# A change to a kernel

A Trainium2 kernel in raw Bass. Each change is traced through the code before it is run; then its result is given, and at the end why.

## The inputs

From the reference program:

~~~python
D_MODEL = 1024
BATCH = 1
SEQ = 256
DEPTH = 2
D_FF = 2816
N_EVEN = (DEPTH + 1) // 2
N_ODD = DEPTH // 2
N_ADA = 9
EPS = 1e-6
NEG_INF = -1e30
Q_BLOCK = 128
CONV_WIDTH = 512
CONV_GROUPS = 8
CONV_TAPS = 3
MLA_HEADS = 8
MLA_NOPE = 64
MLA_ROPE = 32
MLA_V = 64
Q_LORA = 256
KV_LORA = 128
ROPE_THETA = 10000.0
HY_IN = 3 * CONV_WIDTH + Q_LORA + KV_LORA + MLA_ROPE
HY_MIX = CONV_WIDTH + MLA_HEADS * MLA_V
NSA_HEADS = 16
NSA_KV_HEADS = 2
NSA_GROUP = NSA_HEADS // NSA_KV_HEADS
NSA_DK = 64
CMP_BLOCK = 32
CMP_STRIDE = 16
CMP_HID = 128
SLC_BLOCK = 64
N_SEL = 8
WINDOW = 512
FORCE_SCORE = 1e4
NSA_KV_W = 2 * NSA_KV_HEADS * NSA_DK
NSA_IN = NSA_HEADS * NSA_DK + 3 * NSA_KV_W + 3 * NSA_HEADS
N_MIXERS = 2
CONV_WIDTH_2 = 31
N_HEADS = 8
HEAD_DIM = 64
QK_WIDTH = N_HEADS * 2 * HEAD_DIM
V_WIDTH = N_HEADS * 2 * HEAD_DIM
RMS_EPS = 1e-6
SUBLN_EPS = 1e-5
LN_EPS = 1e-5
N_CONV_LAYERS = (DEPTH + 1) // 2
N_ATTN_LAYERS = DEPTH // 2
_drawn_inputs = setup_inputs
def setup_inputs(seed=0):
    out = dict(first_inputs(seed))
    for name, value in second_inputs(seed + 1).items():
        if name != "x":
            out[name + "_2"] = value
    return out
def setup_inputs(seed=0):
    import zlib
    import numpy as np
    out = dict(_drawn_inputs(seed))
    spreads = {}
    factors = {'norm_g': 3.615,
     'hy_q_norm': 8.0,
     'hy_kv_norm': 8.0,
     'nsa_cmp_pe': 21.264,
     'nsa_gate_b': 23.262,
     'attn_lambda_q1_2': 6.694,
     'attn_lambda_q2_2': 3.944,
     'conv_b_pw1_2': 2.667,
     'conv_ln_b_2': 2.809}
    for name, (base, spread) in spreads.items():
        noise = np.random.default_rng([zlib.crc32(name.encode()), seed]).standard_normal(out[name].shape)
        drawn = base * np.exp(spread * noise) if base else spread * noise
        out[name] = __import__('jax').numpy.asarray(drawn.astype(out[name].dtype))
    for name, factor in factors.items():
        out[name] = (out[name] * factor).astype(out[name].dtype)
    return out
~~~

## The kernel

This version passes the check below. Parts that the changes do not touch are left out, as marked.

~~~python
import math
from contextlib import ExitStack
from itertools import groupby
import numpy as np
import concourse.bass as bass
from concourse import mybir
F32 = mybir.dt.float32
F32R = mybir.dt.float32r
BF16 = mybir.dt.bfloat16
I32 = mybir.dt.int32
ALU = mybir.AluOpType
ACT = mybir.ActivationFunctionType
AXX = mybir.AxisListType.X
P = 128
T = 256
TT = T // P
D = 1024
KD = D // P
FF = 2816
STEP = 2 * P
NSTEP = FF // STEP
# ... lines 22 to 36 left out
    at = 0
# ... lines 38 to 49 left out
NCMP = (T - 32) // 16 + 1
# ... lines 51 to 66 left out
    def take(self, name, n=1):
        v = self.get(name, 0)
        self[name] = v + n
        return v
def program(nc, x_in, pos_in, vec_in, con_in, ada_in, stream_in, out):
    ctx = ExitStack()
    with ctx:
        def sb(name, shape, dt=F32):
            return ctx.enter_context(nc.sbuf_tensor(name, shape, dt))
        def ps(name, shape):
            return ctx.enter_context(nc.psum_tensor(name, shape, F32))
        def sem(name):
            return ctx.enter_context(nc.semaphore(name))
# ... lines 80 to 85 left out
        hf = sb("hf", [P, KD, T])
        h_hi = sb("h_hi", [P, KD, T], F32R)
        h_lo = sb("h_lo", [P, KD, T], F32R)
        silu = sb("silu", [P, 2 * T])
        gf = sb("gf", [P, 2 * T])
        g_hi = sb("g_hi", [P, 2 * T], F32R)
        g_lo = sb("g_lo", [P, 2 * T], F32R)
        z_hi = sb("z_hi", [P, 2 * T], F32R)
# ... lines 94 to 96 left out
        var = sb("var", [P, 8])
# ... lines 98 to 103 left out
        eps_ = sb("eps", [P, 2])
        ident = sb("ident", [P, P])
# ... lines 106 to 113 left out
        small = sb("small", [P, 208])
        hid = sb("hid", [P, 2 * NCMP])
        hid4 = sb("hid4", [P, 2, 4 * NCMP])
        qT = sb("qT", [P, KD, T])
        kT = sb("kT", [P, KD, T])
        vt = sb("vt", [P, TT, D])
        ot = sb("ot", [P, TT, D])
        pr = sb("pr", [P, 3, 2 * T])
        pT = sb("pT", [P, 2, 2 * T])
        nmax = sb("nmax", [P, 4, 4])
        sums = sb("sums", [P, 3, 8])
# ... lines 125 to 130 stand in the diff
        N = ps("N", [P, 512])
        x_loaded = sem("x_loaded")
# ... lines 133 to 146 left out
        x_new = sem("x_new")
# ... lines 148 to 155 left out
        h_ready = sem("h_ready")
# ... lines 157 to 167 left out
        read_act = sem("read_act")
        read_dve = sem("read_dve")
# ... lines 170 to 177 left out
        p_ready = sem("p_ready")
        t_ready = sem("t_ready")
        pt_ready = sem("pt_ready")
        pv_done = sem("pv_done")
        o_read = sem("o_read")
        sqrt_ready = sem("sqrt_ready")
        yg_ready = sem("yg_ready")
# ... lines 185 to 190 stand in the diff
        blk_ready = sem("blk_ready")
        cmp_hi = sem("cmp_hi")
        cmp_in = sem("cmp_in")
# ... lines 194 to 199 stand in the diff
        dw_done = sem("dw_done")
# ... lines 201 to 206 left out
        def v(name, i=0, n=1, rows=slice(None)):
            at = VEC[name][0] + i
            return vec[rows, at:at + n]
# ... lines 210 to 212 left out
        def mm3(out_, w_hi, w_lo, r_hi, r_lo, start, stop, **kw):
            nc.tensor.matmul(out_, w_hi, r_hi, start=start, stop=False, **kw)
            nc.tensor.matmul(out_, w_hi, r_lo, start=False, stop=False, **kw)
            return nc.tensor.matmul(out_, w_lo, r_hi, start=False, stop=stop, **kw)
# ... lines 217 to 245 left out
        def ada_chunks(buf):
# ... lines 247 to 249 left out
            return [t[:, 2 * k:2 * k + 2, :].rearrange("p a b -> p (a b)") for t in
# ... lines 251 to 258 stand in the diff
            return Y[:, 2 * b:2 * b + 2, :].rearrange("p k t -> p (k t)") if b < 2 else AB[:, 0, :]
        def turn_bank(G):
            return Y[:, 4 + 2 * (G % 2):6 + 2 * (G % 2), :].rearrange("p k t -> p (k t)")
        def out_bank(bt):
            return M if bt % 2 == 0 else N
# ... lines 264 to 266 left out
        cos_, sin_ = ot[:, 1, 512:768], ot[:, 1, 768:1024]
# ... lines 268 to 275 stand in the diff
            gs = []
# ... lines 277 to 312 left out
        def diff_groups():
            gs = []
            for pair in range(4):
                for t in range(TT):
                    for h in (2 * pair, 2 * pair + 1):
                        gs.append(dict(
# ... lines 319 to 327 stand in the diff
        DEFERRED = (6, 8, 9, 11)
# ... lines 329 to 331 left out
        def y_bank(b):
            return Y[:, 2 * b:2 * b + 2, :].rearrange("p k t -> p (k t)")
# ... lines 334 to 351 left out
            def next_slab():
                j = c.take("slab")
                load(j % 3, j, j // 3)
# ... lines 355 to 418 left out
        def _(pe):
            c = Count()
            def slab():
                j = c.take("slab")
                pe.wait_ge(lo_done[j % 3], j // 3 + 1)
                return hi[j % 3], lo[j % 3], used[j % 3]
# ... lines 425 to 578 left out
            def result(*readers):
                o = c.take("res")
                old = c.setdefault("hist", [])
                if o >= 2:
                    for s_, n_ in old[o - 2]:
                        pe.wait_ge(s_, n_)
                old.append([r if isinstance(r, tuple) else (READERS[r], c.take("read_" + r) + 1) for r in readers])
                return AB[:, o % 2, :]
            def halves(bank):
                return [bank[:, 0:T], bank[:, T:2 * T]]
            def all_read():
                pe.wait_ge(read_act, c["read_a"])
                pe.wait_ge(read_dve, c["read_d"])
# ... lines 592 to 601 left out
            def tokens(outs, n):
                w_hi, w_lo, done = slab()
                for t in range(TT):
                    for k in range(KD):
                        mm = mm3(outs[t], h_hi[:, k, t * P:(t + 1) * P], h_lo[:, k, t * P:(t + 1) * P],
                                 w_hi[:, k * 2 * P:k * 2 * P + n], w_lo[:, k * 2 * P:k * 2 * P + n],
                                 k == 0, k == KD - 1)
                return mm.then_inc(done, 1)
# ... lines 610 to 623 left out
            def attention(groups, lead, beside=None):
                g0 = c.take("grp", len(groups))
                b0 = c.take("batch", groups[-1]["batch"] + 1)
                def scores(g):
# ... lines 628 to 644 left out
                    for u, (q_ap, k_ap, bias) in enumerate(gr["units"]):
                        out_ = score_bank(g, lead)[:, u * gr["room"]:u * gr["room"] + gr["nk"]]
                        nc.tensor.matmul(out_, q_ap, k_ap, start=True, stop=not bias)
                        for i, (b_at, l_ap, r_ap) in enumerate(bias):
                            mm = nc.tensor.matmul(out_[:, b_at:b_at + r_ap.shape[-1]], l_ap, r_ap, start=False,
                                                  stop=(i == len(bias) - 1))
# ... lines 651 to 657 stand in the diff
                        w = gr["heads"] * gr["room"]
# ... lines 659 to 665 stand in the diff
                                                     ident[:, :])
                            n += 1
                    mm.then_inc(t_ready, 1)
                def values(g):
                    G, gr = g0 + g, groups[g]
                    pe.wait_ge(pt_ready, G + 1)
                    if "values" in gr:
                        done, count = values_read[gr["values"]]
                        pe.wait_ge(done, count)
                    bt = b0 + gr["batch"]
                    if bt >= 2:
                        pe.wait_ge(o_read, bt - 1)
# ... lines 678 to 695 left out
            def hybrid():
# ... lines 697 to 724 left out
                for t in range(TT):
# ... lines 726 to 728 left out
                    mm.then_inc(res_ready if t == 0 else done, 1)
# ... lines 730 to 732 left out
                attention(mla_groups(), LEAD["mla"], {0: conv_slab("c"), 1: conv_slab("y"), 2: conv_slab("y")})
                pe.wait_ge(o_read, c["batch"])
# ... lines 735 to 796 stand in the diff
                out_product()
# ... lines 798 to 857 left out
                def queries(pair):
                    return lambda: (feature_half(0), feature_half(1))
                def keys(pair):
                    return lambda: feature_half(0)
                def keys_then_values(pair):
                    def run():
                        feature_half(1)
                        keys_read[pair] = c["read_a"]
                        token_half(0)
                    return run
                def values(pair):
                    def run():
                        token_half(1)
                        values_read[pair] = (read_act, c["read_a"])
# ... lines 872 to 875 left out
                attention(diff_groups(), LEAD["diff"], beside)
# ... lines 877 to 915 left out
        def _(act):
            c = Count()
            def link(ins):
                act_n = c.take("link") + 1
                ins.then_inc(act_link, 1)
                act.wait_ge(act_link, act_n)
# ... lines 922 to 926 left out
            def next_slab():
                if c.get("ahead", 0):
                    c["ahead"] -= 1
                else:
                    j = c.take("slab")
                    split(j % 3, j // 3)
# ... lines 933 to 1040 left out
            def ready(j):
                j += c["base"]
                act.wait_ge(used[j % 3], j // 3 + 1)
            def passing(n=1):
                act.wait_ge(res_ready, c.take("passing", n) + n)
            def halves(bank):
                return [bank[:, 0:T], bank[:, T:2 * T]]
            def bank():
                return AB[:, c.take("res") % 2, :]
            def read(ins):
                c.take("read_a")
# ... lines 1052 to 1062 stand in the diff
                    if "new" in gr:
# ... lines 1064 to 1069 stand in the diff
                        to_sums = sums[:, bt % 3, :]
                    for u in range(gr.get("heads", len(gr["units"]))):
                        at = u * gr["room"]
                        ins = nc.scalar.activation(
                            pr[:, G % 3, at:at + gr["nk"]], score_bank(s_, lead)[:, at:at + gr["nk"]], ACT.Exp,
                            bias=nmax[:, G % 4, u:u + 1], accum_out=to_sums[:, gr["sums"] + u:gr["sums"] + u + 1])
# ... lines 1076 to 1084 stand in the diff
                        scale = 1.0 if gain_ is None else gain_
                        nc.scalar.activation(h_hi[:, k, :], halves(bk)[cc], ACT.Copy, scale=scale
                                             ).then_inc(hh_ready, 1)
            def hybrid():
# ... lines 1089 to 1092 left out
                for n, (to, k1) in enumerate(((0, 2), (2, 1))):
# ... lines 1094 to 1096 left out
                    act.wait_ge(read_act, c["read_a"])
# ... lines 1098 to 1130 left out
                attention(mla_groups(), LEAD["mla"], {0: lambda: copy_u(3, 7), 1: next_slab, 2: next_slab, 3: next_slab})
# ... lines 1132 to 1135 left out
                for k in range(4):
                    nc.scalar.activation(h_hi[:, k, :], hf[:, 4 + k, :], ACT.Copy).then_inc(hh_ready, 1)
# ... lines 1138 to 1142 left out
            def nsa():
                start_mixer()
                for _ in range(3):
# ... lines 1146 to 1206 stand in the diff
            def conformer():
                start_mixer()
# ... lines 1209 to 1232 left out
            def diff():
# ... lines 1234 to 1236 left out
                def queries(pair):
                    ready(3 * pair)
                    read(nc.scalar.activation(qT[:, 2 * pair:2 * pair + 2, :].rearrange("p k t -> p (k t)"), bank(),
                                              ACT.Copy, scale=0.125))
                    next_slab()
                def keys(pair):
                    ready(3 * pair + 1)
                    b3 = bank().rearrange("p (h t) -> p h t", h=2)
                    h = 2 * pair
                    nc.scalar.activation(kz[0:64, h:h + 2, 0, :], b3[0:64, :, :], ACT.Copy)
                    read(nc.scalar.activation(kz[64:128, h:h + 2, 1, :], b3[64:128, :, :], ACT.Copy))
                    next_slab()
# ... lines 1249 to 1256 left out
                act.wait_ge(kt_zeroed, 2)
                queries(0)
                keys(0)
                values(0)
# ... lines 1261 to 1270 stand in the diff
                next_slab()
# ... lines 1272 to 1278 left out
        def _(dve):
            c = Count()
            def link(ins):
                n = c.take("link") + 1
                ins.then_inc(dve_link, 1)
                dve.wait_ge(dve_link, n)
# ... lines 1285 to 1288 left out
            def next_slab():
                if c.get("ahead", 0):
                    c["ahead"] -= 1
                else:
                    j = c.take("slab")
                    split(j % 3, j // 3)
# ... lines 1295 to 1589 left out
            def ready(j):
                j += c["base"]
                dve.wait_ge(used[j % 3], j // 3 + 1)
            def passing(n=1):
                dve.wait_ge(res_ready, c.take("passing", n) + n)
            def bank():
                return AB[:, c.take("res") % 2, :]
            def halves(bank_):
                return [bank_[:, 0:T], bank_[:, T:2 * T]]
# ... lines 1599 to 1604 stand in the diff
                b0 = c.take("batch", groups[-1]["batch"] + 1)
                for s_ in range(n + lead + 2):
                    if s_ < n:
                        G, gr = g0 + s_, groups[s_]
                        nu = gr.get("heads", len(gr["units"]))
                        dve.wait_ge(s_ready, G + 1)
# ... lines 1611 to 1616 stand in the diff
                        G, gr = g0 + s_ - lead, groups[s_ - lead]
                        dve.wait_ge(t_ready, G + 1)
                        if G >= 2:
                            dve.wait_ge(pv_done, G - 1)
# ... lines 1621 to 1637 stand in the diff
                        if gain_ is None:
                            ins = nc.vector.tensor_tensor(h_lo[:, k, :], halves(bk)[cc], h_hi[:, k, :].bitcast(F32),
# ... lines 1640 to 1643 left out
                        ins.then_inc(h_ready, 1)
            def hybrid():
# ... lines 1646 to 1708 left out
                def batch(t, bt):
                    reciprocals(bt, 8)
                    nc.vector.tensor_tensor(ot[:, t, 0:512].rearrange("p (h n) -> p h n", h=8),
                                            out_bank(bt)[:, :].rearrange("p (h n) -> p h n", h=8),
                                            rec[:, 0:8].unsqueeze(2).to_broadcast([P, 8, 64]), ALU.mult
                                            ).then_inc(o_read, 1)
                def gate_b(m, j):
                    def run():
                        ready(j)
                        y = hf[:, 4 + 2 * m:6 + 2 * m, :].rearrange("p k t -> p (k t)")
                        nc.vector.tensor_tensor(y, bank(), y, ALU.mult).then_inc(yc_done, 1)
                        next_slab()
# ... lines 1721 to 1723 left out
                attention(mla_groups(), LEAD["mla"], batch, {0: lambda: conv(3), 1: gate_b(0, 8), 2: gate_b(1, 9), 3: last})
                hh0 = c.take("hh", KD)
                c.take("h", KD)
                for k in range(4):
                    dve.wait_ge(hh_ready, hh0 + k + 1)
                    nc.vector.tensor_tensor(h_lo[:, k, :], hf[:, 4 + k, :], h_hi[:, k, :].bitcast(F32), ALU.subtract
                                            ).then_inc(h_ready, 1)
# ... lines 1731 to 1733 left out
            def nsa():
# ... lines 1735 to 1737 left out
                nc.vector.memset(kt3[64:128, :, 0, :], 0.0).then_inc(kt_zeroed, 1)
                nc.vector.tensor_reduce(head_of, ident[0:4 * NCMP, 0:4 * NCMP].rearrange("p (u n) -> p u n", u=4), AXX,
                                        ALU.add).then_inc(dve_link, 1)
                of_heads = c.take("link") + 1
# ... lines 1742 to 1748 stand in the diff
                    for half in range(2):
                        at = kv * 32 + half * 16
                        pe_ = vec[:, VEC["pe"][0] + at:VEC["pe"][0] + at + 16:2].unsqueeze(2).to_broadcast([P, 8, NCMP])
                        for g in range(2):
                            ins = nc.vector.tensor_tensor(to[:, g, 8 * half:8 * half + 8, :],
# ... lines 1754 to 1788 stand in the diff
                            bk[0:4 * NCMP, g * 64:(g + 1) * 64].unsqueeze(1).to_broadcast([4 * NCMP, 4, 64]),
# ... lines 1790 to 1796 stand in the diff
                    t, second = divmod(rest, 2)
                    if second:
                        w, at, to = 256, 8, silu
# ... lines 1800 to 1809 left out
                    nc.vector.tensor_tensor(to[:, 0:w].rearrange("p (h n) -> p h n", h=nh),
                                            out_bank(bt)[:, 0:w].rearrange("p (h n) -> p h n", h=nh),
                                            rec[:, at:at + nh].unsqueeze(2).to_broadcast([P, nh, 64]), ALU.mult
                                            ).then_inc(o_read, 1)
                    dve.wait_ge(o_read, bt + 1)
                    o = ot[:, t, 256 * j:256 * j + 256]
                    if second:
                        nc.vector.tensor_tensor(o, o, silu[:, 0:256], ALU.add).then_inc(nsa_ot, 1)
                        dve.wait_ge(nsa_ot, b_ // 2 + 1)
# ... lines 1819 to 1832 stand in the diff
                start_mixer()
# ... lines 1834 to 1875 left out
                for k in range(KD):
                    dve.wait_ge(hh_ready, hh0 + k + 1)
                    nc.vector.tensor_tensor(h_lo[:, k, :], kT[:, k, :], h_hi[:, k, :].bitcast(F32), ALU.subtract
                                            ).then_inc(h_ready, 1)
                next_slab()
                ahead()
            def diff():
                start_mixer()
                nc.vector.memset(kz[0:64, :, 1, :], 0.0)
                nc.vector.memset(kz[64:128, :, 0, :], 0.0).then_inc(kt_zeroed, 1)
                nc.vector.tensor_tensor(small[:, 4:6], v("lam", 0, 2), v("lam", 2, 2), ALU.mult).then_inc(lam_in, 1)
# ... lines 1887 to 1890 left out
                dve.wait_ge(lam_exp, 1)
# ... lines 1892 to 1919 stand in the diff
                c.take("h", KD)
                beside = {s_: next_slab for s_ in (0, 1, 3, 4, 5, 7, 8, 9, 11)}
                beside.update({12: lambda: (next_slab(), turn_pair(0)), 13: lambda: turn_pair(1)})
                attention(diff_groups(), LEAD["diff"], batch, beside)
# ... lines 1924 to 2006 left out
    parts = {
        "c": chunks_(i["c"]), "ada_b": chunks_(i["ada_b"]), "norm_g": chunks_(i["norm_g"]),
        "final_g": chunks_(i["final_g"]), "hy_conv": chunks_(i["hy_conv_w"]), "q_norm": chunks_(i["hy_q_norm"]),
        "kv_norm": chunks_(i["hy_kv_norm"]), "pe": pe, "ffn_pre": chunks_(i["ffn_norm_pre_2"]),
        "ffn_post": chunks_(i["ffn_norm_post_2"]), "mix_pre": chunks_(i["mix_norm_pre_2"]),
        "mix_post": chunks_(i["mix_norm_post_2"]), "b_pw1": chunks_(i["conv_b_pw1_2"]),
# ... lines 2013 to 2017 left out
    for name, (_, n) in VEC.items():
# ... lines 2019 to 2042 left out
~~~

## The check

Each version is built for the chip and then run in the instruction-level simulator with its race detector on. The run must end, and the outputs must be finite and agree with the reference within bounds. A version can fail by a data race, a semaphore race, a deadlock, NaN or inf, wrong values, a read of memory that it has not written, or a refusal by the build. The simulator fills memory that was never written with NaN and refuses most reads of bytes that still belong to an earlier tile.

## Change 1, to the kernel above

~~~diff
--- before.py
+++ after.py
@@ -125,6 +125,8 @@
         nsums = sb("nsums", [P, 2, 12])
         rec = sb("rec", [P, 12])
         gates = sb("gates", [P, TT, 48])
+        head_sq = sb("head_sq", [P, 2, 4])
+        ratio = sb("ratio", [P, 2, 2])
         Y = ps("Y", [P, KD, T])
         AB = ps("AB", [P, 2, 512])
         M = ps("M", [P, 512])
@@ -185,6 +187,7 @@
         acc_ready = sem("acc_ready")
         up_scaled = sem("up_scaled")
         ot_ready = sem("ot_ready")
+        maps_ready = sem("maps_ready")
         nsa_ot = sem("nsa_ot")
         turned = sem("turned")
         cmp_copied = sem("cmp_copied")
@@ -194,6 +197,8 @@
         hid_ready = sem("hid_ready")
         kt_zeroed = sem("kt_zeroed")
         gate_in = sem("gate_in")
+        gate_copied = sem("gate_copied")
+        gate_turned = sem("gate_turned")
         gate_ready = sem("gate_ready")
         diag_ready = sem("diag_ready")
         dw_part = sem("dw_part")
@@ -251,8 +256,8 @@
                     (kT[:, :, :], vt[:, :, :].rearrange("p a (b t) -> p (a b) t", t=T)) for k in range(KD // 2)]
         def first_bank(q):
             return [y_bank(2), AB[:, 0, :], AB[:, 1, :], y_bank(3)][q]
-        LEAD = {"mla": 1, "nsa": 1, "diff": 1}
-        NSA_SLABS = [4, 5, 6, 7, 8, 9, 10, 11, 0, 1, 2, 3, 12, 13, 14, 15]
+        LEAD = {"mla": 1, "nsa": 2, "diff": 1}
+        NSA_SLABS = [4, 5, 6, 10, 7, 9, 0, 11, 8, 1, 2, 3, 12, 13, 14, 15]
         DIFF_SLABS = [4 * part + j for j in range(4) for part in range(3)] + [12, 13, 14, 15]
         def score_bank(g, lead):
             b = g % (lead + 1)
@@ -268,8 +273,10 @@
         blocks = [hf[:, 2 * kv:2 * kv + 2, :].rearrange("p k t -> p (k t)")[:, 0:32 * NCMP] for kv in range(2)]
         kcz = small[:, 8:8 + 4 * NCMP].rearrange("p (m n) -> p m n", m=2)
         vblk = [hf[0:4 * NCMP, 6 + g, :] for g in range(2)]
+        gate_rows = vt[0:48, 0, 512:768]
         head_of = small[0:4 * NCMP, 72:76]
         TAPS = 31
+        diff_sums = sums[:, :, :].rearrange("p a b -> p (a b)")[:, 0:16].rearrange("p (s u) -> p s u", s=4)
         taps_dve = [DVE_TAPS] * (KD - 2) + [15, 15]
         diag = [a.rearrange("p t (n m) -> p (t n) m", m=P) for a in (vt, ot)]
         def mla_groups():
@@ -319,9 +326,8 @@
                             units=[(qT[:, h, t * P:(t + 1) * P], kz[:, h, m, :],
                                     [(0, slope_b[:, h, :], dist_b[:, t, :])]) for m in range(2)],
                             nk=T, room=T, tiles=TT, batch=2 * pair + t, sums=(h % 2) * 2,
-                            keys=pair, values=pair,
-                            pv=[(((h % 2) * 2 + m) * P, [vt[:, j, h * P:(h + 1) * P] for j in range(TT)])
-                                for m in range(2)]))
+                            keys=pair, values=pair, maps=1,
+                            pv=[((h % 2) * P, [vt[:, j, h * P:(h + 1) * P] for j in range(TT)])]))
             return gs
         def step_slots(j):
             return [((j + r) % 3, (j + r) // 3 - 1) for r in range(3)]
@@ -651,7 +657,10 @@
                     mm.then_inc(s_ready, 1)
                 def transposes(g):
                     G, gr = g0 + g, groups[g]
-                    pe.wait_ge(p_ready, G + 1)
+                    if "maps" in gr:
+                        pe.wait_ge(maps_ready, g + 1)
+                    else:
+                        pe.wait_ge(p_ready, G + 1)
                     if G >= 2:
                         pe.wait_ge(pt_ready, G - 1)
                     if gr.get("flat"):
@@ -659,7 +668,7 @@
                         nc.tensor.transpose(turn_bank(G)[0:w, 0:P], pr[:, G % 3, 0:w], ident[:, :]).then_inc(t_ready, 1)
                         return
                     n = 0
-                    for u in range(len(gr["units"])):
+                    for u in range(gr.get("maps", len(gr["units"]))):
                         for t in range(gr["tiles"]):
                             at = u * gr["room"] + t * P
                             mm = nc.tensor.transpose(turn_bank(G)[:, n * P:(n + 1) * P], pr[:, G % 3, at:at + P],
@@ -735,62 +744,89 @@
                 turn(4)
                 out_product()
             def nsa():
-                by_chunk([result("m"), result("m")])
-                for j in (2, 3):
-                    features(halves(result("a")))
-                tokens(halves(result("d")), 2 * P)
-                bank = result("g")
-                tokens([bank[:, 0:48], bank[:, 48:96]], 48)
-                all_read()
-                for kv in range(2):
+                by_chunk([y_bank(0), y_bank(1)])
+                features(halves(result("a")))
+                def parts(w, outs, which):
+                    w_hi, w_lo, done = w
+                    for i in which:
+                        cc, k = divmod(i, KD)
+                        at = k * 2 * P + cc * P
+                        mm = mm3(outs[cc], w_hi[:, at:at + P], w_lo[:, at:at + P], h_hi[:, k, :], h_lo[:, k, :],
+                                 k == 0, k == KD - 1)
+                        if i == 2 * KD - 1:
+                            mm.then_inc(done, 1)
+                def compressed(kv, between):
                     w_hi, w_lo, done = slab()
                     pe.wait_ge(cmp_in, kv + 1)
-                    bank = result("h")
+                    out_ = (M, N)[kv][:, 0:2 * NCMP]
                     th, tl = ((g_hi, g_lo), (z_hi, z_lo))[kv]
                     for j in range(16):
-                        mm = mm3(bank[:, 0:2 * NCMP], w_hi[:, j * P:(j + 1) * P], w_lo[:, j * P:(j + 1) * P],
+                        mm = mm3(out_, w_hi[:, j * P:(j + 1) * P], w_lo[:, j * P:(j + 1) * P],
                                  th[:, j * 2 * NCMP:(j + 1) * 2 * NCMP], tl[:, j * 2 * NCMP:(j + 1) * 2 * NCMP],
                                  j == 0, j == 15)
-                    mm.then_inc(done, 1)
-                features(halves(result("a")))
+                        if j == 15:
+                            mm.then_inc(done, 1)
+                        between(j)
+                held = {}
+                def window_keys(j):
+                    if j == 3:
+                        held["w"], held["outs"] = slab(), halves(result("a"))
+                    if j >= 3:
+                        parts(held["w"], held["outs"], range(3 * (j - 3) // 2, 3 * (j - 2) // 2) if j < 13 else
+                              range(15, 16) if j == 13 else ())
+                compressed(0, window_keys)
+                w_hi, w_lo, done = slab()
+                for k in range(KD):
+                    at = k * 2 * P
+                    mm = mm3(y_bank(2)[0:48, 0:T], w_hi[:, at:at + 48], w_lo[:, at:at + 48], h_hi[:, k, :], h_lo[:, k, :],
+                             k == 0, k == KD - 1)
+                mm.then_inc(done, 1)
+                held["w"], held["outs"] = slab(), halves(result("a"))
                 keys_read["q", 0] = c["read_a"]
+                parts(held["w"], held["outs"], range(KD))
+                pe.wait_ge(gate_copied, 1)
+                for t in range(TT):
+                    mm = nc.tensor.transpose(y_bank(3)[:, t * 48:(t + 1) * 48], gate_rows[:, t * P:(t + 1) * P],
+                                             ident[0:48, 0:48])
+                mm.then_inc(gate_turned, 1)
+                compressed(1, lambda j: parts(held["w"], held["outs"], [KD + j // 2] if j % 2 else ()))
+                tokens(halves(result("d")), 2 * P)
+                all_but_queries = c["read_d"]
                 pe.wait_ge(hid_ready, 2)
-                bank = result("a")
-                nc.tensor.matmul(bank[:, 0:2 * NCMP], v("cmp_w2k", 0, 128), hid[:, :], start=True, stop=True
+                c.take("read_a")
+                nc.tensor.matmul(M[:, 64:64 + 2 * NCMP], v("cmp_w2k", 0, 128), hid[:, :], start=True, stop=True
                                  ).then_inc(res_ready, 1)
                 keys_read["cmp", 0] = c["read_a"]
-                bank = result("d")
+                c.take("read_d")
                 for g in range(2):
-                    mm = nc.tensor.matmul(bank[0:4 * NCMP, g * 64:(g + 1) * 64], hid4[:, g, :], v("cmp_w2v", 0, 64),
-                                          start=True, stop=True)
+                    mm = nc.tensor.matmul(N[0:4 * NCMP, P + g * 64:P + (g + 1) * 64], hid4[:, g, :],
+                                          v("cmp_w2v", 0, 64), start=True, stop=True)
                 mm.then_inc(res_ready, 1)
                 values_read["cmp", 0] = (read_dve, c["read_d"])
+                pe.wait_ge(read_dve, all_but_queries)
+                pe.wait_ge(gate_in, 1)
                 held = {}
+                single = [(read_dve, all_but_queries)]
+                def only(reader):
+                    pe.wait_ge(*single[-1])
+                    single.append(reader)
+                    return AB[:, 1, :]
                 def query_part(j, part):
-                    def run():
-                        if part == 0:
-                            held["slab"], held["outs"] = slab(), halves(result("a"))
-                            keys_read["q", j] = c["read_a"]
-                        w_hi, w_lo, done = held["slab"]
-                        cc, k0 = part // 2, KD // 2 * (part % 2)
-                        for k in range(k0, k0 + KD // 2):
-                            at = k * 2 * P + cc * P
-                            mm = mm3(held["outs"][cc], w_hi[:, at:at + P], w_lo[:, at:at + P], h_hi[:, k, :],
-                                     h_lo[:, k, :], k == 0, k == KD - 1)
-                        if part == 3:
-                            mm.then_inc(done, 1)
-                    return run
+                    if part == 0:
+                        held["w"], held["outs"] = slab(), halves(only((read_act, c.take("read_a") + 1)))
+                        keys_read["q", j] = c["read_a"]
+                    parts(held["w"], held["outs"], (2 * part, 2 * part + 1))
                 def turn_pair(pair):
                     pe.wait_ge(nsa_ot, 2 * pair + 2)
-                    bank = result((h_ready, c["h"] + 2 * pair + 2))
+                    bank = only((h_ready, c["h"] + 2 * pair + 2))
                     for cc in range(2):
                         for t in range(TT):
                             at = (2 * pair + cc) * P
                             mm = nc.tensor.transpose(bank[:, cc * T + t * P:cc * T + (t + 1) * P],
                                                      ot[:, t, at:at + P], ident[:, :])
                     mm.then_inc(turned, 1)
-                beside = {8 * (j - 1) + s_: query_part(j, part) for j in range(1, 4)
-                          for part, s_ in enumerate((1, 2, 4, 5))}
+                beside = {8 * (j - 1) + s_: (lambda j=j, some=some: [query_part(j, part) for part in some])
+                          for j in range(1, 4) for s_, some in enumerate(((0,), (1,), (2,), (3,), (4,), (5, 6), (7,)))}
                 beside.update({25: lambda: turn_pair(0), 27: lambda: turn_pair(1), 30: lambda: turn_pair(2)})
                 attention(nsa_groups(), LEAD["nsa"], beside)
                 turn_pair(3)
@@ -1052,11 +1088,14 @@
                 ins.then_inc(read_act, 1)
             def operand():
                 return c.take("hh", KD)
-            def attention(groups, lead, beside=None):
+            def attention(groups, lead, beside=None, evict=None):
                 g0 = c.take("grp", len(groups))
                 b0 = c.take("batch", groups[-1]["batch"] + 1)
                 for s_, gr in enumerate(groups):
                     G, bt = g0 + s_, b0 + gr["batch"]
+                    if evict and s_ >= lead + 2 and groups[s_ - lead - 1]["batch"] != groups[s_ - lead - 2]["batch"]:
+                        act.wait_ge(pv_done, G - lead - 1)
+                        evict(groups[s_ - lead - 2]["batch"], b0)
                     act.wait_ge(m_ready, G + 1)
                     if G >= 3:
                         act.wait_ge(t_ready, G - 2)
@@ -1064,6 +1103,10 @@
                         if gr["new"] and gr["sums"] == 4 and gr["batch"] >= 4:
                             act.wait_ge(o_read, bt - 3)
                         to_sums = nsums[:, gr["batch"] // 2 % 2, :]
+                    elif "maps" in gr:
+                        if gr["batch"] >= 4:
+                            act.wait_ge(ot_ready, gr["batch"] // 2 - 1)
+                        to_sums = diff_sums[:, gr["batch"] % 4, :]
                     else:
                         if gr["sums"] == 0 and bt >= 3:
                             act.wait_ge(o_read, bt - 2)
@@ -1076,9 +1119,13 @@
                     ins.then_inc(p_ready, 1)
                     if beside and s_ in beside:
                         beside[s_]()
-            def turn(n_chunks, gain_=None, first=0):
+                for g in range(len(groups) - lead - 2, len(groups)):
+                    if evict and (g == len(groups) - 1 or groups[g + 1]["batch"] != groups[g]["batch"]):
+                        act.wait_ge(pv_done, g0 + g + 1)
+                        evict(groups[g]["batch"], b0)
+            def turn(n_chunks, gain_=None, first=0, own=None):
                 for m in range(n_chunks // 2):
-                    bk = bank()
+                    bk = bank() if own is None else own
                     act.wait_ge(turned, c.take("turned") + 1)
                     for cc in range(2):
                         k = first + 2 * m + cc
@@ -1146,61 +1193,62 @@
                     next_slab()
                 for kv in range(2):
                     ready(kv)
-                    bk = bank()
                     to = (silu, gf)[kv]
-                    b3, t3 = (a.rearrange("p (g t) -> p g t", g=2) for a in (bk, to[:, :]))
+                    b3, t3 = (a.rearrange("p (g t) -> p g t", g=2) for a in (y_bank(kv), to[:, :]))
                     nc.scalar.activation(t3[0:64, :, :], b3[0:64, :, :], ACT.Copy)
                     nc.scalar.activation(t3[64:128, :, 0:T - 1], b3[64:128, :, 1:T], ACT.Copy
                                          ).then_inc(cmp_copied, 1)
                     next_slab()
-                act.wait_ge(kt_zeroed, 1)
-                for n in range(2):
-                    ready(2 + n)
+                    act.wait_ge(blk_ready, kv + 1)
+                    nc.scalar.activation((g_hi, z_hi)[kv][:, 0:32 * NCMP], blocks[kv], ACT.Copy).then_inc(cmp_hi, 1)
+                def keys(n, j):
+                    ready(j)
                     bk = bank()
                     k3 = kT[:, 4 * n:4 * n + 4, :].rearrange("p (g m) t -> p g m t", g=2)
                     b3 = bk.rearrange("p (g t) -> p g t", g=2)
                     nc.scalar.activation(k3[0:64, :, 0, :], b3[0:64, :, :], ACT.Copy)
                     read(nc.scalar.activation(k3[64:128, :, 1, :], b3[64:128, :, :], ACT.Copy))
-                    next_slab()
-                    act.wait_ge(blk_ready, n + 1)
-                    nc.scalar.activation((g_hi, z_hi)[n][:, 0:32 * NCMP], blocks[n], ACT.Copy).then_inc(cmp_hi, 1)
-                c.take("res", 2)
+                act.wait_ge(kt_zeroed, 1)
+                keys(0, 2)
+                next_slab()
+                ready(3)
+                nc.scalar.activation(hid[:, :], M[:, 0:2 * NCMP], ACT.Silu).then_inc(hid_ready, 1)
+                next_slab()
+                keys(1, 4)
+                next_slab()
+                ready(5)
+                nc.scalar.activation(gate_rows, y_bank(2)[0:48, 0:T], ACT.Copy).then_inc(gate_copied, 1)
                 next_slab()
                 act.wait_ge(gate_in, 1)
                 nc.scalar.activation(gates[:, :, :], gates[:, :, :], ACT.Sigmoid).then_inc(gate_ready, 1)
-                next_slab()
-                for kv in range(2):
-                    ready(6 + kv)
-                    bk = bank()
-                    if kv == 0:
-                        ins = nc.scalar.activation(hid[:, :], bk[:, 0:2 * NCMP], ACT.Silu)
-                    else:
-                        for g in range(2):
-                            ins = nc.scalar.activation(
-                                hid4[:, g, :].rearrange("p (u n) -> p u n", u=4),
-                                bk[:, g:g + 2 * (NCMP - 1) + 1:2].unsqueeze(1).to_broadcast([P, 4, NCMP]), ACT.Silu)
-                    ins.then_inc(hid_ready, 1)
-                    next_slab()
-                def queries(j):
-                    ready(8 + j)
-                    read(nc.scalar.activation(qT[:, 2 * j:2 * j + 2, :].rearrange("p k t -> p (k t)"), bank(), ACT.Copy,
+                ready(7)
+                for g in range(2):
+                    ins = nc.scalar.activation(
+                        hid4[:, g, :].rearrange("p (u n) -> p u n", u=4),
+                        N[:, g:g + 2 * (NCMP - 1) + 1:2].unsqueeze(1).to_broadcast([P, 4, NCMP]), ACT.Silu)
+                ins.then_inc(hid_ready, 1)
+                def queries(j, bk):
+                    ready((6, 9, 10, 11)[j])
+                    read(nc.scalar.activation(qT[:, 2 * j:2 * j + 2, :].rearrange("p k t -> p (k t)"), bk, ACT.Copy,
                                               scale=0.125))
-                queries(0)
+                queries(0, bank())
+                c.take("res")
+                next_slab()
+                nc.scalar.activation(eps_[:, 1:2], eps_[:, 0:1], ACT.Exp)
+                next_slab()
                 passing()
-                bk = bank()
-                nc.scalar.activation(kcz[0:64, 0, :], bk[0:64, 0:2 * NCMP], ACT.Copy)
-                read(nc.scalar.activation(kcz[64:128, 1, :], bk[64:128, 0:2 * NCMP], ACT.Copy))
+                nc.scalar.activation(kcz[0:64, 0, :], M[0:64, 64:64 + 2 * NCMP], ACT.Copy)
+                read(nc.scalar.activation(kcz[64:128, 1, :], M[64:128, 64:64 + 2 * NCMP], ACT.Copy))
                 c.take("passing")
-                c.take("res")
-                next_slab()
                 operand()
                 def turn_pair(pair):
-                    turn(2, first=2 * pair)
-                beside = {8 * (j - 1) + 6: (lambda j=j: queries(j)) for j in range(1, 4)}
-                beside.update({8 * (j - 1) + 7: next_slab for j in range(1, 4)})
+                    turn(2, first=2 * pair, own=AB[:, 1, :])
+                beside = {8 * (j - 1) + 6: (lambda j=j: queries(j, AB[:, 1, :])) for j in range(1, 4)}
+                beside.update({9: next_slab, 17: next_slab})
                 beside.update({25: lambda: turn_pair(0), 27: lambda: turn_pair(1), 30: lambda: turn_pair(2)})
                 attention(nsa_groups(), LEAD["nsa"], beside)
                 turn_pair(3)
+                next_slab()
                 sqrt_table()
                 next_slab()
                 ahead()
@@ -1261,10 +1309,21 @@
                 passing()
                 nc.scalar.activation(small[:, 6:8], bank()[:, 0:2], ACT.Exp, scale=float(P)).then_inc(lam_exp, 1)
                 operand()
+                def evict(b_, b0):
+                    pair, t = divmod(b_, 2)
+                    if pair >= 2 and t == 0:
+                        act.wait_ge(ot_ready, pair - 1)
+                    at = pair * 2 * P
+                    o = out_bank(b0 + b_)[:, 0:2 * P]
+                    nc.scalar.activation(ot[:, t, at:at + 2 * P], o, ACT.Copy)
+                    for h in range(2):
+                        ins = nc.scalar.activation(hf[:, b_, h * P:(h + 1) * P], o[:, h * P:(h + 1) * P], ACT.Square,
+                                                   accum_out=head_sq[:, pair % 2, 2 * t + h:2 * t + h + 1])
+                    ins.then_inc(o_read, 1)
                 beside = {4 * (pair - 1) + i: (lambda run=run, pair=pair: run(pair)) for pair in range(1, 4)
                           for i, run in ((0, queries), (2, keys), (3, values))}
                 beside.update({12: lambda: turn_pair(0), 13: lambda: turn_pair(1)})
-                attention(diff_groups(), LEAD["diff"], beside)
+                attention(diff_groups(), LEAD["diff"], beside, evict)
                 turn_pair(2)
                 turn_pair(3)
                 sqrt_table()
@@ -1599,6 +1658,14 @@
             def reciprocals(bt, n):
                 link(nc.vector.tensor_scalar(rec[:, 0:n], sums[:, bt % 3, 0:n], 1e-20, None, ALU.max))
                 link(nc.vector.reciprocal(rec[:, 0:n], rec[:, 0:n]))
+            def combine(G, gr):
+                s_ = diff_sums[:, gr["batch"] % 4, gr["sums"]:gr["sums"] + 2]
+                r = ratio[:, G % 2, :]
+                dve.wait_ge(p_ready, G + 1)
+                link(nc.vector.reciprocal(r[:, 0:1], s_[:, 1:2]))
+                link(nc.vector.tensor_scalar(r[:, 1:2], s_[:, 0:1], r[:, 0:1], small[:, 204:205], ALU.mult, ALU.mult))
+                p1, p2 = pr[:, G % 3, 0:T], pr[:, G % 3, T:2 * T]
+                nc.vector.scalar_tensor_tensor(p1, p2, r[:, 1:2], p1, ALU.mult, ALU.add).then_inc(maps_ready, 1)
             def attention(groups, lead, batch, beside=None):
                 n = len(groups)
                 g0 = c.take("grp", n)
@@ -1611,6 +1678,8 @@
                         sc = score_bank(s_, lead)[:, 0:nu * gr["room"]].rearrange("p (u r) -> p u r", u=nu)[:, :, 0:gr["nk"]]
                         nc.vector.tensor_reduce(nmax[:, G % 4, 0:nu], sc, AXX, ALU.max, negate=True
                                                 ).then_inc(m_ready, 1)
+                    if 1 <= s_ <= n and "maps" in groups[s_ - 1]:
+                        combine(g0 + s_ - 1, groups[s_ - 1])
                     if beside and s_ in beside:
                         beside[s_]()
                     if lead <= s_ < n + lead:
@@ -1621,17 +1690,20 @@
                         if gr.get("flat"):
                             r, w = gr["heads"] * gr["room"], P
                         else:
-                            r, w = P, len(gr["units"]) * gr["tiles"] * P
+                            r, w = P, gr.get("maps", len(gr["units"])) * gr["tiles"] * P
                         nc.vector.tensor_copy(pT[0:r, G % 2, 0:w], turn_bank(G)[0:r, 0:w]).then_inc(pt_ready, 1)
                     if s_ >= lead + 2:
                         g = s_ - lead - 2
                         if g == n - 1 or groups[g + 1]["batch"] != groups[g]["batch"]:
-                            dve.wait_ge(pv_done, g0 + g + 1)
                             bt = groups[g]["batch"]
+                            if "maps" in groups[g]:
+                                dve.wait_ge(o_read, b0 + bt + 1)
+                            else:
+                                dve.wait_ge(pv_done, g0 + g + 1)
                             batch(bt, b0 + bt)
-            def turn(n_chunks, gain_=None, first=0):
+            def turn(n_chunks, gain_=None, first=0, own=None):
                 for m in range(n_chunks // 2):
-                    bk = bank()
+                    bk = bank() if own is None else own
                     dve.wait_ge(hh_ready, c["hh"] - KD + first + 2 * m + 2)
                     for cc in range(2):
                         k = first + 2 * m + cc
@@ -1742,7 +1814,6 @@
                 for _ in range(3):
                     next_slab()
                 for kv in range(2):
-                    c.take("res")
                     dve.wait_ge(cmp_copied, kv + 1)
                     src = (silu, gf)[kv][:, :].rearrange("p (g n j s) -> p g j n s", g=2, j=8, s=2)
                     to = blocks[kv].rearrange("p (j n g) -> p g j n", n=NCMP, g=2)
@@ -1754,35 +1825,32 @@
                                                           src[:, g, :, half:half + NCMP, 0], pe_, ALU.add)
                     ins.then_inc(blk_ready, 1)
                     next_slab()
-                for kv in range(2):
-                    next_slab()
                     dve.wait_ge(cmp_hi, kv + 1)
                     th, tl = ((g_hi, g_lo), (z_hi, z_lo))[kv]
                     nc.vector.tensor_tensor(tl[:, 0:32 * NCMP], blocks[kv], th[:, 0:32 * NCMP].bitcast(F32),
                                             ALU.subtract).then_inc(cmp_in, 1)
-                c.take("res", 2)
-                ready(4)
-                nc.vector.tensor_copy(vt[:, :, 0:2 * P], bank().rearrange("p (a b) -> p a b", a=TT)
-                                      ).then_inc(read_dve, 1)
-                c.take("read_d")
-                next_slab()
-                ready(5)
-                nc.vector.tensor_tensor(gates[:, :, :], bank()[:, 0:96].rearrange("p (a b) -> p a b", a=TT),
+                c.take("res", 3)
+                for _ in range(3):
+                    next_slab()
+                dve.wait_ge(gate_turned, 1)
+                nc.vector.tensor_tensor(gates[:, :, :], y_bank(3)[:, 0:96].rearrange("p (a b) -> p a b", a=TT),
                                         v("gate_b", 0, 48).unsqueeze(1).to_broadcast([P, TT, 48]), ALU.add
                                         ).then_inc(gate_in, 1)
                 next_slab()
-                c.take("res", 4)
                 dve.wait_ge(gate_ready, 1)
                 for t in range(TT):
                     g0 = gates[:, t, 0:48:3]
                     link(nc.vector.tensor_scalar(g0, g0, small[:, t:t + 1], None, ALU.mult))
-                for _ in range(2):
-                    next_slab()
+                next_slab()
+                ready(8)
+                nc.vector.tensor_copy(vt[:, :, 0:2 * P], bank().rearrange("p (a b) -> p a b", a=TT)
+                                      ).then_inc(read_dve, 1)
+                c.take("read_d")
                 def compressed_values():
                     c.take("passing")
                     passing()
                     dve.wait_ge(dve_link, of_heads)
-                    bk = bank()
+                    bk = N[:, P:2 * P]
                     for g in range(2):
                         ins = nc.vector.tensor_tensor(
                             vblk[g].rearrange("p (u d) -> p u d", u=4),
@@ -1790,7 +1858,6 @@
                             head_of.unsqueeze(2).to_broadcast([4 * NCMP, 4, 64]), ALU.mult)
                     ins.then_inc(read_dve, 1)
                     c.take("read_d")
-                    c.take("res", 3)
                     next_slab()
                 def batch(b_, bt):
                     j, rest = divmod(b_, 4)
@@ -1819,14 +1886,15 @@
                     else:
                         link(nc.vector.tensor_tensor(o, gf[:, 0:256], gf[:, 256:512], ALU.add))
                 def turn_pair(pair):
-                    turn(2, first=2 * pair)
+                    turn(2, first=2 * pair, own=AB[:, 1, :])
                 c.take("hh", KD)
                 c.take("h", KD)
-                beside = {8 * (j - 1) + 7: next_slab for j in range(1, 4)}
+                beside = {10: next_slab, 18: next_slab}
                 beside.update({0: compressed_values, 25: lambda: turn_pair(0), 27: lambda: turn_pair(1),
                                30: lambda: turn_pair(2)})
                 attention(nsa_groups(), LEAD["nsa"], batch, beside)
                 turn_pair(3)
+                next_slab()
                 next_slab()
                 ahead()
             def conformer():
@@ -1892,28 +1960,20 @@
                 c.take("passing")
                 link(nc.vector.tensor_scalar(small[:, 204:205], small[:, 7:8], small[:, 6:7], -LAMBDA_INIT,
                                              ALU.subtract, ALU.add))
-                def head_norms(pair):
-                    sq = hf[:, 0:2, :].rearrange("p t (h n) -> p t h n", h=2)
+                def batch(b_, bt):
+                    pair, t = divmod(b_, 2)
+                    if t == 0:
+                        return
+                    first = diff_sums[:, 2 * pair % 4:2 * pair % 4 + 2, 0:4:2]
+                    v4 = var[:, 0:4]
+                    link(nc.vector.scalar_tensor_tensor(v4.rearrange("p (t h) -> p t h", t=TT), first, 1e-5, first,
+                                                        ALU.mult, ALU.mult))
+                    link(nc.vector.scalar_tensor_tensor(v4, head_sq[:, pair % 2, :], 1.0 / P, v4, ALU.mult, ALU.add))
+                    rsqrt(rec[:, 0:4], v4, gf[:, 0:4])
                     o = ot[:, :, pair * 2 * P:(pair + 1) * 2 * P].rearrange("p t (h n) -> p t h n", h=2)
-                    link(nc.vector.tensor_tensor(sq, o, o, ALU.mult))
-                    link(nc.vector.tensor_reduce(rec[:, 0:4].rearrange("p (t h) -> p t h", t=TT), sq, AXX, ALU.add))
-                    link(nc.vector.tensor_scalar(var[:, 0:4], rec[:, 0:4], 1.0 / P, 1e-5, ALU.mult, ALU.add))
-                    rsqrt(rec[:, 0:4], var[:, 0:4], gf[:, 0:4])
                     nc.vector.tensor_tensor(o, o, rec[:, 0:4].rearrange("p (t h) -> p t h", t=TT).unsqueeze(3
                                             ).to_broadcast([P, TT, 2, P]), ALU.mult).then_inc(ot_ready, 1)
-                def batch(b_, bt):
-                    hp, t = divmod(b_, 2)
-                    reciprocals(bt, 4)
-                    link(nc.vector.tensor_scalar(rec[:, 1:4:2], rec[:, 1:4:2], small[:, 204:205], None, ALU.mult))
-                    g4 = gf[:, :].rearrange("p (h n) -> p h n", h=4)
-                    link(nc.vector.tensor_tensor(g4, out_bank(bt)[:, :].rearrange("p (h n) -> p h n", h=4),
-                                                 rec[:, 0:4].unsqueeze(2).to_broadcast([P, 4, P]), ALU.mult))
-                    nc.vector.tensor_tensor(ot[:, t, hp * 2 * P:(hp + 1) * 2 * P].rearrange("p (h n) -> p h n", h=2),
-                                            g4[:, 0:4:2, :], g4[:, 1:4:2, :], ALU.add).then_inc(o_read, 1)
-                    dve.wait_ge(o_read, bt + 1)
-                    if t == 1:
-                        head_norms(hp)
-                        dve.wait_ge(ot_ready, hp + 1)
+                    dve.wait_ge(ot_ready, pair + 1)
                 def turn_pair(pair):
                     turn(2, gain_=gain[:, 0:1], first=2 * pair)
                 c.take("hh", KD)
~~~

### Trace

1. Hunks in order.
 - New SBUF `head_sq`, `ratio`; new semaphores `maps_ready`, `gate_copied`, `gate_turned`.
 - `LEAD["nsa"]` 1→2, so NSA scores use y_bank(0), y_bank(1), `AB[:, 0, :]`; `NSA_SLABS` is permuted, still 16 entries.
 - `gate_rows` in `vt`; `diff_sums` as four slots over `sums`.
 - `diff_groups`: `maps=1`, one PV per head.
 - PE: transposes wait `maps_ready`; the `nsa` prologue is interleaved over Y, AB, M, N; queries and turns use `AB[:, 1, :]`.
 - ACT: `evict`, the `own` bank, a new `nsa` order, a new `next_slab` placement.
 - DVE: `combine`, a new `nsa` order, a new `next_slab` placement, a new diff `batch`.

2. Growth: `head_sq` is 8 fp32 and `ratio` 4 fp32 per partition, 48 bytes. Three semaphores are added. No total can be formed from the printed lines, and the growth is small.

3. PE slab order. `by_chunk` on two banks takes indices 0,1 (entries 4,5); `features` takes 2 (entry 6); `compressed(0)` takes 3 (entry 10); at j=3 `held["w"]` takes 4 (entry 7); the gate product 5 (entry 9); query 0 takes 6 (entry 0); `compressed(1)` 7 (entry 11); `tokens` 8 (entry 8); queries 1..3 take 9, 10, 11; the output product has 12..15. This matches the new list. One slab each for `by_chunk`'s banks is the only reading that fits 16 entries. PE consumes 16.

4. Does the interleaving lose a product? `window_keys`: j=3 gives range(0,1), j=4 range(1,3), j=12 range(13,15), j=13 range(15,16); all 16 parts are covered. Query 0 has `range(KD)`, then `KD + j // 2` for odd j, 8..15. Groups open together lie in M or N and in AB, so no `first_mm` clears another group's bits; within one AB bank cc 0 closes before cc 1 starts. The Trainium skill's PSUM page says only bits over the bank are cleared, not data, so the finished half survives.

5. Are M and N safe in the prologue? `hid` reads M[:,0:30] after `ready(3)`; PE writes M[:,64:94] only after `pe.wait_ge(hid_ready, 2)`. N likewise: `hid4` reads it before the second `hid_ready`, then the product lands at columns 128..255. No overlap in time.

6. Y banks: ACT reads y_bank(0/1) before `cmp_copied`; `cmp_in` 2 follows from it through `blk_ready` and `cmp_hi`, and `compressed(1)` waits for it before any score. y_bank(2) is read before `gate_copied`, which PE awaits; y_bank(3) is read before `gate_in`, which PE awaits before attention. AB's tokens are covered by `all_but_queries`. These are ordered.

7. Result counters: PE takes four results (a, a, a, d). ACT takes keys, keys, queries, plus `c.take("res")`: four. DVE takes 3 and one `bank()`: four. Parity agrees.

8. Do ACT and DVE split as many slabs as PE consumes? Each call of `next_slab` takes one slab number or consumes one "ahead" credit. Old ACT count in `nsa`: 3 at the start, 2 in the kv loop, 2 in the n loop, 1 before `gate_in`, 1 after the sigmoid, 2 in the hidden-layer loop, 1 after `kcz`, 3 in `beside`, 1 after `sqrt_table()`: 16. Old DVE: 3 + 2 + 2 + 1 + 1 + 2 + 1 in `compressed_values` + 3 + 1 = 16. Both equal the list length.

9. New ACT count:
 - 3 at the start (indices 0..2);
 - 2 in the kv loop (3, 4);
 - after `keys(0, 2)` (5), after `hid` (6), after `keys(1, 4)` (7), after `gate_rows` (8);
 - after `queries(0, bank())` (9), after the Exp on `eps_` (10);
 - the one after `kcz` is removed with `c.take("res")`;
 - `beside.update({9: next_slab, 17: next_slab})` (11, 12);
 - after `turn_pair(3)` (13), after `sqrt_table()` (14).

 That is 15; index 15 has no call before `ahead()`.

10. New DVE count: 3 (0..2), 2 in the kv loop (3, 4), `for _ in range(3)` (5..7), one after `gate_in` (8), one before `ready(8)` (9), `compressed_values` (10), `{10: next_slab, 18: next_slab}` (11, 12), two after `turn_pair(3)` (13, 14). Also 15, so the two engines agree with each other but not with PE.

11. Could `ahead()` make it up? Its body is left out. The visible `next_slab` gives back each credit (`c["ahead"] -= 1`), so work done ahead replaces later calls one for one. Read that way, the deficit of one is carried onward: the fourth output slab would be split by the ahead call, and every later slab one place late, until PE's `pe.wait_ge(lo_done[j % 3], j // 3 + 1)` for a last slab has no producer. If `ahead()` splits nothing here, the fourth output slab of `nsa` stalls at that same wait. A body that fills up to an absolute index would absorb it, but the exact 16 of the older version gives no sign of that.

12. Earlier stalls? Index j needs slab j−3 used: 9 follows query 0, 10 follows `compressed(1)`, 11 at `beside` 9 follows tokens, 12 at 17 follows query 1, 13 and 14 follow queries 2 and 3. Query 3 starts at step 16, after 11 is split at 9/10. Gate handshake: DVE has split 5..7 before `gate_turned`, and PE needs at most 6. No earlier cycle appears.

13. Attention at lead 2: DVE rewrites `nmax[:, G % 4]` at step G after step G−1 waited for the transposes of G−3, so exp G−4 is over. `pr` slots: ACT waits `t_ready` G−2. The waits in `scores` are left out.

14. Diff: `combine` at step s_ handles s_−1 after `p_ready`, before the `t_ready` wait of the same step; PE transposes after `maps_ready`. `diff_sums` reuse waits `ot_ready`. `evict` reads M or N after `pv_done`, then increments `o_read`; `hf[:, b_, ...]` has b_ 0..7 against KD = 8. Nothing breaks here.

15. Weighing: banks, parity and handshakes hold. The slab count is short on every schedule, 15 splits against 16 consumed on both splitting engines. The forecast is a hang of PE on `lo_done`, with doubt only over the unseen `ahead()`.

Verdict before the run: it deadlocks (chance of passing: 22 in 100).

### Result

The version failed with a data race.

~~~text
PsumBankConflict: PSUM bank conflict (core 0): DVE READ(Y) and the earlier PE WRITE(Y) both use PSUM bank 2, partitions 0-31, and nothing orders them: the earlier instruction is PE instruction #6849 and engine DVE is only synchronized with PE instructions through #6801.
Prior Instruction I-4679 :  PE Matmult out=[dt.float32@Y_set+1280:[[2048, 128], [1, 256]]] in=[dt.float32r@h_hi_set+1792:[[2048, 128], [1, 256]], dt.float32r@lo1_set+1920:[[2048, 128], [1, 128]]] start_tensor_calc=False stop_tensor_calc=True tile_size=(128, 128) tile_position=(0, 0)  update:S[used1]++1
Current Instruction I-12664 : DVE TensorScalarPtr wait:S[used0]>=43 out=[dt.float32@x_set+1024:[[2048, 128], [1, 256]]] in=[dt.float32@Y_set+1024:[[2048, 128], [1, 256]], dt.float32@gate_set+4:[[8, 128], [1, 1]], dt.float32@x_set+1024:[[2048, 128], [1, 256]]] op0=AluOpType.mult reverse0=False op1=AluOpType.add reverse1=False apply_transpose=False is_tensor_scalar_addr=False is_scalar_tensor_tensor=True is_tensor_tensor_scan=False negate_second_output=False  update:S[x_new]++1
~~~

## Trying a fix

Steps 9 to 11 found it: 15 splits against PE's 16 slabs. DVE's `used0` >= 43 is slab 126; PE's conflicting write, bumping `used1`, is slab 127. DVE's output wait, likely derived from its short count, is one early. Both engines need one more `next_slab` in `nsa`.

~~~diff
--- before.py
+++ after.py
@@ -1245,5 +1245,5 @@
                     turn(2, first=2 * pair, own=AB[:, 1, :])
                 beside = {8 * (j - 1) + 6: (lambda j=j: queries(j, AB[:, 1, :])) for j in range(1, 4)}
-                beside.update({9: next_slab, 17: next_slab})
+                beside.update({1: next_slab, 9: next_slab, 17: next_slab})
                 beside.update({25: lambda: turn_pair(0), 27: lambda: turn_pair(1), 30: lambda: turn_pair(2)})
                 attention(nsa_groups(), LEAD["nsa"], beside)
@@ -1890,5 +1890,5 @@
                 c.take("hh", KD)
                 c.take("h", KD)
-                beside = {10: next_slab, 18: next_slab}
+                beside = {2: next_slab, 10: next_slab, 18: next_slab}
                 beside.update({0: compressed_values, 25: lambda: turn_pair(0), 27: lambda: turn_pair(1),
                                30: lambda: turn_pair(2)})
~~~

ACT and DVE now both make 16 calls. Index 11 comes at steps 1 and 2, after `tokens` frees slab 8; 12 and 13 come after queries 1 and 2. The keys are unused, and ACT's step 1 does not wait for DVE's step 2. The remaining risk is a left-out wait in `split` or the loader, or a second fault in the diff part. Chance of passing: 87 in 100.

The patched version passed the check.

The run confirms that one more split on ACT and one on DVE clear the conflict and leave no other fault for the check to report; the patched version was not run on a chip. That DVE's wait takes its number from the short count rests on left-out lines, as the try's "likely" says. The patch cures the fault and gives up nothing of the change. Neither hunk was tested alone.

## Why change 1 failed

The deciding rule is the code's slab arithmetic: where PE finishes its slabs in number order, as in the output product, a `used` wait covers a bank only if the slab number it waits for is not below that of PE's last write to the bank. Before the change, 16 calls on each splitting engine matched PE's 16 slabs. The unordered gap, #6801 to #6849, is 48 instructions: one slab of 2 chunks × 8 k × 3 matmuls. A run on a chip could be harmed: the Trainium skill's PSUM page says a VectorE read during a TensorE write to one bank and quadrant raises `PSUM_COLLISION` and can return wrong data.

The trace in hindsight. Steps 9 and 10 counted rightly, and the repair bears them out. Step 11 went wrong. It followed the shortage only to "a last slab has no producer" and took the hang for the first failure, as if every consumer would merely run late.

The printed `ready` shows the other outcome. If `c["base"]` is one too low, `dve.wait_ge(used[j % 3], j // 3 + 1)` is satisfied by the preceding slab, so a reader runs early while the program still moves. The `used` waits had to be followed beside the `lo_done` waits. Step 15 repeated the error by weighing only the hang, and its statement that the banks hold is false, since the run reports a conflict in a bank of Y. Whether the failing version would also hang later was not shown.

Step 6 closed the Y banks only for accesses in the prologue of `nsa`; it did not ask which later reads of Y rest on slab numbers. The step 12 account of the splits inside `nsa` still holds.

To carry over. When a change rearranges calls that advance a counter kept separately by each engine, compare the totals, then follow a difference into every wait whose semaphore index or value comes from that counter. A count one too low can let a reader pass early before it leaves any wait unsatisfied.
